# A change to a kernel

A Trainium2 kernel in raw Bass. Each change is traced through the code before it is run; then its result is given, and at the end why.

## The inputs

From the reference program:

~~~python
D_MODEL = 2048
BATCH = 1
SEQ = 512
DEPTH = 1
DEC_BATCH = 1
DEC_SEQ = 64
PAST_LEN = 128
CHUNK = 64
N_META = 16
HEAD_DIM = 64
MIX_WIDTH = D_MODEL
FOX_WIDTH = MIX_WIDTH // 2
SWA_WIDTH = MIX_WIDTH - FOX_WIDTH
N_FOX_HEADS = FOX_WIDTH // HEAD_DIM
N_SWA_HEADS = SWA_WIDTH // HEAD_DIM
N_SWA_KV = N_SWA_HEADS // 4
SWA_GROUP = N_SWA_HEADS // N_SWA_KV
SWA_KV_WIDTH = N_SWA_KV * HEAD_DIM
WINDOW = 128
WINDOW_CHUNKS = WINDOW // CHUNK
N_BUCKETS = 32
MAX_DISTANCE = 128
Q_BLOCK = 128
ALPHA = (2 * DEPTH) ** 0.25
BETA = (8 * DEPTH) ** -0.25
LN_EPS = 1e-5
NEG = -1e30
SCALE = HEAD_DIM ** -0.5
SPLIT_SIZES = (FOX_WIDTH, FOX_WIDTH, FOX_WIDTH, FOX_WIDTH, N_FOX_HEADS,
               SWA_WIDTH, SWA_KV_WIDTH, SWA_KV_WIDTH, SWA_WIDTH)
IN_COLS = sum(SPLIT_SIZES)
kernel_name = "hybrid_fox_swa_streaming_step"
_drawn_inputs = setup_inputs
def setup_inputs(seed: int = 0) -> dict:
    key = jax.random.key(seed)
    ks = jax.random.split(key, 16)
    swa_len = min(WINDOW, PAST_LEN)
    f32 = jnp.float32
    return {
        "x_prompt": jax.random.normal(ks[0], (BATCH, SEQ, D_MODEL), f32),
        "x_sample": jax.random.normal(ks[1], (DEC_BATCH, DEC_SEQ, D_MODEL), f32),
        "cache_fox_k": jax.random.normal(ks[2], (DEPTH, DEC_BATCH, PAST_LEN, N_FOX_HEADS, HEAD_DIM), f32),
        "cache_fox_v": jax.random.normal(ks[3], (DEPTH, DEC_BATCH, PAST_LEN, N_FOX_HEADS, HEAD_DIM), f32),
        "cache_fox_logf": jax.nn.log_sigmoid(2.0 + jax.random.normal(ks[4], (DEPTH, DEC_BATCH, PAST_LEN, N_FOX_HEADS), f32)),
        "cache_swa_k": jax.random.normal(ks[5], (DEPTH, DEC_BATCH, swa_len, N_SWA_KV, HEAD_DIM), f32),
        "cache_swa_v": jax.random.normal(ks[6], (DEPTH, DEC_BATCH, swa_len, N_SWA_KV, HEAD_DIM), f32),
        "meta_tokens": jax.random.normal(ks[7], (N_META, D_MODEL), f32),
        "w_in": jax.random.normal(ks[8], (DEPTH, D_MODEL, IN_COLS), f32) * D_MODEL ** -0.5,
        "b_forget": 2.0 + 0.5 * jax.random.normal(ks[9], (DEPTH, N_FOX_HEADS), f32),
        "swa_sinks": 0.5 * jax.random.normal(ks[10], (DEPTH, N_SWA_HEADS), f32),
        "rel_bias": 0.1 * jax.random.normal(ks[11], (N_BUCKETS, N_SWA_HEADS), f32),
        "w_out": jax.random.normal(ks[12], (DEPTH, MIX_WIDTH, D_MODEL), f32) * (MIX_WIDTH ** -0.5 * BETA),
        "ln_g": 1.0 + 0.05 * jax.random.normal(ks[13], (DEPTH, D_MODEL), f32),
        "ln_b": 0.02 * jax.random.normal(ks[14], (DEPTH, D_MODEL), f32),
    }
def setup_inputs(seed=0):
    import zlib
    import numpy as np
    out = dict(_drawn_inputs(seed))
    spreads = {}
    factors = {'cache_fox_k': 4.382,
     'cache_fox_v': 3.027,
     'cache_fox_logf': 8.0,
     'swa_sinks': 52.661,
     'rel_bias': 24.237,
     'ln_b': 2.793}
    for name, (base, spread) in spreads.items():
        noise = np.random.default_rng([zlib.crc32(name.encode()), seed]).standard_normal(out[name].shape)
        drawn = base * np.exp(spread * noise) if base else spread * noise
        out[name] = __import__('jax').numpy.asarray(drawn.astype(out[name].dtype))
    for name, factor in factors.items():
        out[name] = (out[name] * factor).astype(out[name].dtype)
    return out
~~~

## The kernel

This version passes the check below. Parts that the changes do not touch are left out, as marked.

~~~python
from contextlib import ExitStack
import numpy as np
import concourse.bass as bass
from concourse import mybir
F32 = mybir.dt.float32
F32R = mybir.dt.float32r
ALU = mybir.AluOpType
ACT = mybir.ActivationFunctionType
AX = mybir.AxisListType.X
P = 128
D_MODEL = 2048
SEQ, DEC_SEQ, PAST, N_META = 512, 64, 128, 16
HD, CHUNK = 64, 64
N_HEADS = 16
WINDOW = 128
N_BUCKETS, MAX_DISTANCE = 32, 128
SCALE = HD ** -0.5
ALPHA = 2.0 ** 0.25
LN_EPS = 1e-5
NEG = -1e30
KO = D_MODEL // P
TOK = N_META + SEQ + DEC_SEQ
NQ = SEQ + DEC_SEQ
NEW = N_META + SEQ
C_LEN = NEW + PAST + DEC_SEQ
C_SAMPLE = NEW
KEYS = NEW + DEC_SEQ + PAST
FOX_PAIRS = SWA_PAIRS = N_HEADS // 2
PAIRS = FOX_PAIRS + SWA_PAIRS
KV_SETS = FOX_PAIRS + 2
PROJ_TILES = 4 * FOX_PAIRS + 2 * 2 + 2 * SWA_PAIRS
NT = D_MODEL // 512
OUT_TILES = 4 * NT
W_TILES = PROJ_TILES + OUT_TILES
W_LEN = KO * P
X_CUTS = [0, 1, 2, 4, 6, 8, 10, 12, 14, 16]
X_PARTS = len(X_CUTS) - 1
MT = 5
NORM_CUTS = 4
REL = 384
SLOTS = 2
STEPS = 8
CACHED_AT = 3 * STEPS + 2
SUMS_AT = 2 * STEPS + 2
GATES_TURNED_AT = 3 * STEPS + 3
GROUPS = 4
OUT_STEPS = KO * MT // GROUPS
TILE_STEPS = OUT_STEPS // 4
QTILE = [3, 2, 1, 0, 4]
V_NEW, V_CACHE = 5, 6
def t5_bucket(rel):
    half, exact = N_BUCKETS // 2, N_BUCKETS // 4
    n = abs(rel)
    if n >= exact:
        j = 0
        while j < half - exact - 1 and n * n >= exact * exact * 2 ** (j + 1):
            j += 1
        n = exact + j
    return n + (half if rel > 0 else 0)
def bias_runs():
    buckets = [t5_bucket(i - 255) for i in range(REL)]
    cuts = [0] + [i for i in range(1, REL) if buckets[i] != buckets[i - 1]] + [REL]
    return [(a, b, buckets[a]) for a, b in zip(cuts, cuts[1:])]
class Values:
    META, NEW_KEYS, CACHED = 0, 5, 6
    @staticmethod
    def blocks():
        return ([(0, N_META)] + [(N_META + P * j, P) for j in range(3)], [(N_META + 3 * P, P), (NEW, DEC_SEQ)])
    @staticmethod
    def copies():
        return (P, 1, 3, 0, 1), (P, 4, 1, 1, 0), (DEC_SEQ, V_NEW, 1, 1, 1)
class Fox(Values):
    PIECES = 6
    @staticmethod
    def base(g):
        return 6 * g
    @staticmethod
    def first(i):
        return i + 1 if i else 0
    @staticmethod
    def keys(tile):
        return N_META + P * (tile + 1) if tile < 4 else PAST + DEC_SEQ
    @staticmethod
    def score_pieces(tile):
        return [(0, 272), (272, 528)] if tile == 3 else [(0, Fox.keys(tile))]
    @staticmethod
    def turned_blocks(tile):
        if tile == 4:
            return [(0, V_NEW), (DEC_SEQ, V_CACHE)]
        return [(N_META + P * j, j + 1) for j in range(tile + 1)]
    @staticmethod
    def meta(tile):
        return tile < 4
class Swa(Values):
    PIECES = 5
    @staticmethod
    def base(g):
        return 5 * g + FOX_PAIRS
    @staticmethod
    def first(i):
        return i
    @staticmethod
    def keys(tile):
        return {0: N_META + P, 4: PAST + DEC_SEQ}.get(tile, 2 * P)
    @staticmethod
    def score_pieces(tile):
        return [(0, Swa.keys(tile))]
    @staticmethod
    def turned_blocks(tile):
        if tile == 4:
            return [(0, V_NEW), (DEC_SEQ, V_CACHE)]
        if tile == 0:
            return [(N_META, 1)]
        return [(0, tile), (P, tile + 1)]
    @staticmethod
    def meta(tile):
        return tile == 0
    @staticmethod
    def bias_parts(tile):
        if tile == 4:
            return [(0, DEC_SEQ, PAST), (DEC_SEQ, PAST, 0)]
        return [(0, Swa.keys(tile), 2 * P - Swa.keys(tile))]
class Stretch:
    def __init__(self, tiles, n0, own=None, pair=None, kv=None, kind=None, g=None, kvs=None,
# ... lines 125 to 135 left out
        value = [x + 5 if final else min(x + 7, self.steps - 1) for x in score]
        self.score_at, self.turn_at, self.value_at = score, turn, value
        self.out_at = None if kind is None or keep else value[-1] + 2
        self.before_at = 0 if final else 2
# ... lines 140 to 144 left out
    def at(self, plan, s):
        return [i for i in range(5) if self.kind and plan[i] == s]
    def bank(self, k, h):
        return 2 + h if self.first and k == 1 else h
    def score_out(self, ps, head, piece, n):
        return ps[:, 5, 2 * P * head:2 * P * head + n] if self.final else ps[:, 2 + head + 2 * piece, 0:n]
    def scores_of_both(self, ps, a, b):
        if self.final:
            return ps[:, 5, :].rearrange("p (h n) -> p h n", h=2)[:, :, a:b]
        return ps[:, 2:4, a:b]
    def turn_out(self, ps, head, j):
        if self.final:
            return ps[:, 6, (2 * head + j) * P:(2 * head + j + 1) * P]
        return ps[:, 4 + head, j * P:(j + 1) * P]
    def turned_of_both(self, ps, n):
        both = ps[:, 6, :].rearrange("p (h n) -> p h n", h=2) if self.final else ps[:, 4:6, :]
        return both[:, :, 0:n * P].rearrange("p h (b q) -> p h b q", q=P)
    def turn_meta_out(self, ps, n):
        if self.final:
            return ps[0:2 * N_META, 6, n * P:(n + 1) * P]
        if n == 4:
            return ps[0:2 * N_META, 7, P:2 * P]
        return ps[0:2 * N_META, 4, n * P:(n + 1) * P]
    @staticmethod
    def value_bank_before(tile):
        return 6 if tile < 4 else 7
    def value_bank(self, tile):
        if self.final:
            return 7 if tile < 4 else 5
        return self.value_bank_before(tile)
def build(nc, xT, w_all, w_ff, b_f, lf_cache, k_cache, v_cache, sinks, rel, keep_k, keep_v,
          x_p, x_s, ln_g, ln_b, y_p, y_s, fkT, fvT, lf_out, skT, svT, kept_k, kept_v):
    ctx = ExitStack()
    with ctx:
        place = [(nc.sbuf_base + 63) // 64 * 64]
        def sb(name, shape, dt, at=None):
            size = int(np.prod(shape[1:])) * 4
            if at is None:
                at = place[0]
                place[0] += (size + 31) // 32 * 32
            return nc.alloc_sbuf_tensor_at(name, shape, dt, offset=at)
        def sem(name):
            return ctx.enter_context(nc.semaphore(name))
# ... lines 188 to 191 left out
        LOW = SEQ + 2 * DEC_SEQ
# ... lines 193 to 216 left out
        v_nat = sb("v_nat", [P, 7, P], F32)
        tb = sb("tb", [P, SLOTS, 2, N_META + SEQ], F32)
        tb_meta = sb("tb_meta", [P, SLOTS, 2 * N_META], F32)
        pts = [sb("pt0", [P, 2, 4, P], F32), sb("pt1", [P, 2, 3, P], F32)]
        cbc_at = place[0]
        cbc = sb("cbc", [P, 2, C_LEN], F32)
        bias = sb("bias", [P, 2, 2 * P], F32, at=cbc_at)
        ident = sb("ident", [P, P], F32)
        causal = sb("causal", [P, P], F32, at=spare_at + 2688)
        assert place[0] <= nc.sbuf_usable_end, place[0]
        neg_max, total, recip, sink_exp = (small[:, 6 * i:6 * i + 6].rearrange("p (a b) -> p a b", b=2)
                                           for i in range(4))
        sink_pair, neg_sink, own_meta = (small[:, 24 + 2 * i:26 + 2 * i] for i in range(3))
        wff_parts = sb("wff_parts", [P, KO, 3, N_HEADS], F32R, at=cbc_at + TOK * 4)
        wff = pts[1][:, 0, 0:2, :].rearrange("p a (b c) -> p (a b) c", c=N_HEADS)
        bias_rows, relT, lfc = pts[0][0:16, 0, 0:3, :], pts[0][0:16, 1, 0, 0:32], pts[0][0:16, 1, 1, :]
        bias_rows = bias_rows.rearrange("p a b -> p (a b)")
        gates_at = stage_at + PAIRS // 2 * TOK * 4
        gate_terms = sb("gate_terms", [N_HEADS, 5, TOK], F32, at=gates_at)
        z, e, u1, wk, az = (gate_terms[:, i, :] for i in range(5))
        cT = sb("cT", [N_HEADS, C_LEN], F32, at=gates_at + 5 * TOK * 4)
        ones = cbc[0:16, 0, 0:TOK]
        lfT = kT[0:16, :]
        more_at, norm_at = attention_at, attention_at + 4 * 4 * W_LEN
        wh += [sb(f"wh{2 + i}", [P, W_LEN], F32R, at=more_at + 2 * i * 4 * W_LEN) for i in range(2)]
        wl += [sb(f"wl{2 + i}", [P, W_LEN], F32R, at=more_at + (2 * i + 1) * 4 * W_LEN) for i in range(2)]
        stats = sb("stats", [P, MT, NT, 6], F32, at=norm_at)
        moments = sb("moments", [P, MT, 2], F32, at=norm_at + 512)
        rstd = sb("rstd", [P, 2, MT], F32, at=norm_at + 576)
        eps = sb("eps", [P, 1], F32, at=norm_at + 640)
        sample_high = sb("sample_high", [P, 512], F32, at=norm_at + 704)
        gain = sb("gain", [P, D_MODEL], F32, at=w_raw_at)
        shift = sb("shift", [P, D_MODEL], F32, at=w_raw_at + 4 * W_LEN)
        ps = ctx.enter_context(nc.psum_tensor("ps", [P, 8, 512], F32))
        T_BANK, O_BANK = 4, 6
        c_rows = nc.dram_tensor("c_rows", [N_HEADS, C_LEN], F32, kind="Internal").ap()
        rel_rows = nc.dram_tensor("rel_rows", [N_HEADS, REL], F32, kind="Internal").ap()
        rel_copies = nc.dram_tensor("rel_copies", [N_HEADS, P, REL], F32, kind="Internal").ap()
        x_loaded = [sem(f"x_loaded{i}") for i in range(X_PARTS)]
        wff_loaded, small_loaded = sem("wff_loaded"), sem("small_loaded")
        wff_high, wff_low = sem("wff_high"), sem("wff_low")
        w_part_loaded = [sem(f"w_part_loaded{i}") for i in range(6)]
        w_quarter_high, w_quarter_low = sem("w_quarter_high"), sem("w_quarter_low")
        w_loaded = [sem("w_loaded0"), sem("w_loaded1")]
        x_high, x_low = sem("x_high"), sem("x_low")
        w_high, w_low = sem("w_high"), sem("w_low")
        projected = [sem("projected0"), sem("projected1")]
        evacuated = [sem("evacuated0"), sem("evacuated1")]
        gates_joined = sem("gates_joined")
        gates_summed, gate_step, gate_exp = sem("gates_summed"), sem("gate_step"), sem("gate_exp")
        c_ready, c_stored, cq_turned, cq_ready = (sem(n) for n in ("c_ready", "c_stored", "cq_turned", "cq_ready"))
        lf_stored = sem("lf_stored")
        bias_made, bias_stored, bias_copied = sem("bias_made"), sem("bias_stored"), sem("bias_copied")
        constants, ones_made, own_made = sem("constants"), sem("ones_made"), sem("own_made")
        zeros, bias_masked = sem("zeros"), sem("bias_masked")
        row_terms_loaded = sem("row_terms_loaded")
        k_cached, v_cached = sem("k_cached"), sem("v_cached")
        q_high, k_high, k_doubled, k_split = (sem(n) for n in ("q_high", "k_high", "k_doubled", "k_split"))
        kc_high, kc_split = sem("kc_high"), sem("kc_split")
        k_stored, v_stored, kept_stored = sem("k_stored"), sem("v_stored"), sem("kept_stored")
        pair_terms = sem("pair_terms")
        silu_tanh = sem("silu_tanh")
        scored, score_read, masked, max_ready = sem("scored"), sem("score_read"), sem("masked"), sem("max_ready")
        max_raw, exp_done, sink_done, total_done, recip_done, scaled = (
            sem(n) for n in ("max_raw", "exp_done", "sink_done", "total_done", "recip_done", "scaled"))
        turned, turned_read = sem("turned"), sem("turned_read")
        valued, gated = sem("valued"), sem("gated")
        v_turned, v_ready = sem("v_turned"), sem("v_ready")
        mix_high, mix_low = sem("mix_high"), sem("mix_low")
        x_passed = sem("x_passed")
        rows_loaded, norm_loaded = [sem(f"rows_loaded{m}") for m in range(MT)], sem("norm_loaded")
        out_tile_done = sem("out_tile_done")
        out_summed, residual, stat_done = sem("out_summed"), sem("residual"), sem("stat_done")
        moments_ready, root_ready, rstd_ready, eps_ready, centred, normed = (
            sem(n) for n in ("moments_ready", "root_ready", "rstd_ready", "eps_ready", "centred", "normed"))
        sample_joined, sample_added = sem("sample_joined"), sem("sample_added")
        y_stored = sem("y_stored")
        pool_passed = sem("pool_passed")
        def whole(engine, run):
            run(Stretch("vgqk", 0, own=Fox, pair=0, kv=0, first=True))
            with engine.Fori(1, FOX_PAIRS) as g:
                run(Stretch("vgqk", 4 * g, own=Fox, pair=g, kv=g, kind=Fox, g=g - 1, kvs=g))
            for m in range(2):
                first, n0 = FOX_PAIRS + 4 * m, 4 * FOX_PAIRS + 10 * m
                run(Stretch("vgqk", n0, own=Swa, pair=first, kv=FOX_PAIRS + m, kind=Swa if m else Fox,
                            g=first - 1, kvs=FOX_PAIRS + m, turn_before=first - 2 if m else None, keep=True))
                with engine.Fori(first + 1, first + (4 if m == 0 else 3)) as g:
                    run(Stretch("gq", 2 * g + (n0 + 2 - 2 * first), own=Swa, pair=g, kind=Swa, g=g - 1,
                                kvs=FOX_PAIRS + m + 1, turn_before=g - 2, keep=True))
            run(Stretch("gq", PROJ_TILES - 2, own=Swa, pair=PAIRS - 1, kind=Swa, g=PAIRS - 2, kvs=KV_SETS,
                        turn_before=PAIRS - 3, keep=True, last=True))
            run(Stretch("", PROJ_TILES, kind=Swa, g=PAIRS - 1, kvs=KV_SETS, turn_before=PAIRS - 2, final=True))
        def span(kind_of_tile, h):
            if kind_of_tile in "kv":
                return h * (TOK // 2), TOK // 2
            return N_META + h * (NQ // 2), NQ // 2
        opening = [("x", 0), ("w", 0), ("w", 1), ("x", 1), ("x", 2), ("w", 2), ("w", 3), ("x", 3), ("x", 4), ("w", 4),
                   ("w", 5)] + [("x", i) for i in range(5, X_PARTS)]
        def x_part(i):
            return slice(X_CUTS[i], X_CUTS[i + 1])
        def w_part(i):
            first, n = ((0, 1), (1, 1), (2, 2))[i // 2]
            return i % 2, slice(first * (W_LEN // 4), (first + n) * (W_LEN // 4))
        def head_rows(head):
            return slice(HD * head, HD * head + HD)
        def out_split(weights, s):
            t, r = divmod(s, TILE_STEPS)
            if r in (1, 3):
                weights(PROJ_TILES + t + 1, (t + 1) % 2, r // 2, out_free(0, t + 1) if t else None)
        def out_free(nt, q, back=2):
            before, a = divmod(q - back, 4)
            return (out_summed, MT * (nt + before + 1)) if a == 3 else (out_tile_done, 3 * (nt + before) + a + 1)
        def mixed_at(s):
            last = PAIRS - 1
            return [k for k in range(1, PAIRS) if s == (k - 1 if k < last else 16)]
        last_order = [MT - 1, *range(MT - 1)]
        def last_bank(i):
            return (MT + i) % 8
        def norm_cut(i):
            return slice(i * (D_MODEL // NORM_CUTS), (i + 1) * (D_MODEL // NORM_CUTS))
        def row_range(m):
            return slice(0, P) if m < 4 else slice(P - DEC_SEQ, P)
# ... lines 339 to 352 left out
            def load_weights(n, slot, halves):
                sp.wait_ge(w_high, halves)
                sp.wait_ge(w_low, halves)
                sp.dma_start(w_raw[slot][:], w_all[bass.ds(n, 1)].rearrange("a p n -> p (a n)")
                             ).then_inc(w_loaded[slot], 16)
# ... lines 358 to 374 left out
        def _(pool):
            pool.dma_start(kept_k, keep_k).then_inc(kept_stored, 16)
            pool.dma_start(kept_v, keep_v).then_inc(kept_stored, 16)
            nc.gpsimd.memset(ident[:], 0.0).then_inc(constants, 1)
            nc.gpsimd.memset(causal[:], 0.0).then_inc(constants, 1)
            pool.wait_ge(constants, 2)
            nc.gpsimd.affine_select(out=ident[:], in_=ident[:], compare_op=ALU.not_equal, fill=1.0, base=0,
                                    pattern=[[-1, P]], channel_multiplier=1).then_inc(constants, 1)
            nc.gpsimd.affine_select(out=causal[:], in_=causal[:], compare_op=ALU.is_ge, fill=NEG, base=0,
                                    pattern=[[-1, P]], channel_multiplier=1).then_inc(constants, 1)
            nc.gpsimd.memset(q2[:, 2 * NQ:].bitcast(F32), 0.0).then_inc(zeros, 1)
            nc.gpsimd.memset(pt_meta[:], 0.0).then_inc(zeros, 1)
            nc.gpsimd.memset(v_nat[:, Values.META, :], 0.0).then_inc(zeros, 1)
            nc.gpsimd.memset(v_nat[:, V_NEW, :], 0.0).then_inc(zeros, 1)
            nc.gpsimd.memset(cq[:], 0.0).then_inc(zeros, 1)
            pool.wait_ge(constants, 4)
            pool.wait_ge(zeros, 5)
            nc.gpsimd.memset(k_low[HD:P, 0, :].bitcast(F32), 0.0).then_inc(zeros, 1)
            pool.wait_ge(zeros, 6)
            nc.gpsimd.memset(k_low[0:HD, 1, :].bitcast(F32), 0.0).then_inc(zeros, 1)
            pool.wait_ge(zeros, 7)
            nc.gpsimd.memset(own_meta, 1.0).then_inc(own_made, 1)
            pool.wait_ge(own_made, 1)
            nc.gpsimd.affine_select(out=own_meta, in_=own_meta, compare_op=ALU.is_ge, fill=0.0, base=0,
                                    pattern=[[-N_META, 2]], channel_multiplier=1).then_inc(own_made, 1)
            pool.wait_ge(own_made, 2)
            nc.gpsimd.affine_select(out=own_meta, in_=own_meta, compare_op=ALU.is_ge, fill=0.0, base=N_META - 1,
                                    pattern=[[N_META, 2]], channel_multiplier=-1).then_inc(own_made, 1)
            pool.wait_ge(own_made, 3)
            pool.wait_ge(bias_made, 1)
            pool.dma_start(rel_rows, bias_rows).then_inc(bias_stored, 16)
# ... lines 406 to 410 left out
            def load_bias(g):
                for i, (a, b, lo, hi) in enumerate(((0, CHUNK, 0, 3 * CHUNK), (CHUNK, P, CHUNK, 2 * P))):
                    base = rel_copies[bass.ds(2 * g - 2 * FOX_PAIRS, 2), a, P - 1 - a + lo:P - a + lo]
                    src = bass.AP(tensor=base.tensor, offset=base.offset,
                                  ap=[[REL - 1, b - a], [P * REL, 2], [1, hi - lo]])
                    pool.dma_start(bias[a:b, :, lo:hi], src).then_inc(row_terms_loaded, 16)
            def run(st):
# ... lines 418 to 430 left out
                if st.own is Fox:
# ... lines 432 to 435 left out
                    for head in range(2):
                        pool.dma_start(cbc[:, head, :], c_rows[bass.ds(2 * g + head, 1), :]
                                       .rearrange("a n -> (a n)").partition_broadcast(P)
                                       ).then_inc(row_terms_loaded, 16)
# ... lines 440 to 474 left out
        def _(act):
            def weights_high(n, slot, half, free=None):
                raw = slot % 2
                if half == 0:
                    act.wait_ge(w_loaded[raw], 8 * (n - raw))
                    if free is not None:
                        act.wait_ge(*free)
                a = half * (W_LEN // 2)
                nc.scalar.activation(wh[slot][:, a:a + W_LEN // 2], w_raw[raw][:, a:a + W_LEN // 2],
                                     ACT.Copy).then_inc(w_high, 1)
# ... lines 485 to 517 left out
            def cached_high(st):
                act.wait_ge(k_cached, 16 * st.kv + 16)
                for head in range(2):
                    for to in (head_rows(0), head_rows(1)):
                        ins = nc.scalar.activation(k2[to, head, TOK:], kc[head_rows(head), :], ACT.Copy)
                ins.then_inc(kc_high, 1)
            def probabilities(st, i):
                tile, n = QTILE[i], 5 * st.g + i + 1
                act.wait_ge(max_ready, n)
                for head in range(2):
                    t, nm = tb[:, i % SLOTS, head, 0:st.kind.keys(tile)], neg_max[:, i % 3, head:head + 1]
                    nc.scalar.activation(t, t, ACT.Exp, bias=nm, accum_out=total[:, i % 3, head:head + 1]
                                         ).then_inc(exp_done, 1)
                    if st.kind is Swa:
                        nc.scalar.activation(sink_exp[:, i % 3, head:head + 1], sink_pair[:, head:head + 1], ACT.Exp,
                                             bias=nm).then_inc(sink_done, 1)
            def keep_turned(st, i):
                tile, n = QTILE[i], len(st.kind.turned_blocks(QTILE[i]))
                if i >= 2:
                    act.wait_ge(valued, 5 * st.g + i - 1)
                act.wait_ge(turned, 5 * st.g + i + 1)
                ins = nc.scalar.activation(pts[i % 2][:, :, 0:n, :], st.turned_of_both(ps, n), ACT.Copy)
                if st.kind.meta(tile):
                    ins = nc.scalar.activation(pt_meta[0:2 * N_META, i % 2, :], st.turn_meta_out(ps, n), ACT.Copy)
                ins.then_inc(turned_read, 1)
            def opening_splits(st):
                act.wait_ge(wff_loaded, 16)
                nc.scalar.activation(wff_parts[:, :, 0, :], wff, ACT.Copy).then_inc(wff_high, 1)
                nc.scalar.activation(wff_parts[:, :, 1, :], wff, ACT.Copy).then_inc(wff_high, 1)
                for what, i in opening:
                    if what == "x":
                        act.wait_ge(x_loaded[i], 16)
                        nc.scalar.activation(xh[:, x_part(i), :], x_raw[:, x_part(i), :], ACT.Copy
                                             ).then_inc(x_high, 1)
                    else:
                        slot, a = w_part(i)
                        act.wait_ge(w_part_loaded[i], 16)
                        nc.scalar.activation(wh[slot][:, a], w_raw[slot][:, a], ACT.Copy
                                             ).then_inc(w_quarter_high if i < 2 else w_high, 1)
                gates()
                act.wait_ge(zeros, 7)
                weights_high(2, 0, 0, (projected[1], 1))
                evacuate(st, 0, 0)
                evacuate(st, 0, 1)
                weights_high(2, 0, 1)
                evacuate(st, 1, 0)
            def gates():
                act.wait_ge(gates_summed, 1)
                for h in range(2):
                    half = slice(h * (TOK // 2), (h + 1) * (TOK // 2))
                    ins = nc.scalar.activation(e[:, half], ps[32:48, O_BANK + h, 0:TOK // 2], ACT.Copy)
                ins.then_inc(gates_joined, 1)
                act.wait_ge(gate_step, 2)
                nc.scalar.activation(e, az, ACT.Exp, scale=-1.0).then_inc(gate_exp, 1)
                act.wait_ge(gate_step, 3)
                nc.scalar.activation(az, u1, ACT.Ln).then_inc(gate_exp, 1)
            def mixed_high(ko):
                act.wait_ge(gated, 2 * ko + 2)
                nc.scalar.activation(mix_parts[:, ko, 0:NQ], mixT[:, ko, 0:NQ], ACT.Copy).then_inc(mix_high, 1)
            def run(st):
                if st.first:
                    opening_splits(st)
                for s in range(st.begin, st.end + 1):
                    k, r = divmod(s, STEPS)
                    if r == 4 and k < len(st.tiles):
                        evacuate(st, k, 0)
                    if st.last and s == 15:
                        act.wait_ge(x_passed, 1)
                        mixed_high(0)
                    if r == 0 and 1 <= k <= len(st.tiles):
                        evacuate(st, k - 1, 1)
                    if k < len(st.tiles) and r in (1, 5):
                        n = st.n0 + k
                        weights_high(n + 1, (k + 1) % 2, r // 4,
                                     (projected[1], n))
                    for i in st.at(st.score_at, s - 1):
                        probabilities(st, i)
                    for i in st.at(st.turn_at, s - 1):
                        keep_turned(st, i)
                    if st.kv is not None and s == CACHED_AT:
                        cached_high(st)
                    if st.final:
                        out_split(weights_high, s)
                        for ko in mixed_at(s):
                            mixed_high(ko)
            whole(act, run)
            def join_sample(summed, bank):
                act.wait_ge(out_summed, summed)
                nc.scalar.activation(sample_high[P - DEC_SEQ:, :], ps[0:DEC_SEQ, bank, :], ACT.Copy
                                     ).then_inc(sample_joined, 1)
            act.wait_ge(k_stored, 16 * KV_SETS)
            act.wait_ge(v_stored, 16 * KV_SETS)
            with act.Fori(1, NT - 1) as nt:
                join_sample(MT * nt, MT - 1)
                for q in range(1, 5):
                    for half in range(2):
                        weights_high(PROJ_TILES + 4 * nt + q, q % 4, half, out_free(nt, q))
            for q in range(1, 4):
                for half in range(2):
                    weights_high(W_TILES - 4 + q, q, half, out_free(NT - 1, q, back=4))
            join_sample(MT * (NT - 1), MT - 1)
            act.wait_ge(eps_ready, 1)
            for i, m in enumerate(last_order):
                r = row_range(m)
                if i == 0:
                    act.wait_ge(residual, MT * (NT - 1))
                    join_sample(MT * (NT - 1) + 1, last_bank(i))
                act.wait_ge(moments_ready, i + 1)
                nc.scalar.activation(rstd[r, 0, m:m + 1], moments[r, m, 1:2], ACT.Sqrt,
                                     bias=eps[r, :]).then_inc(root_ready, 1)
        @block.vector
        def _(dve):
            def weights_low(n, slot, half, free=None):
                dve.wait_ge(w_high, 2 * n + half + 1)
                a = slice(half * (W_LEN // 2), (half + 1) * (W_LEN // 2))
                nc.vector.tensor_tensor(wl[slot][:, a], w_raw[slot % 2][:, a], wh[slot][:, a].bitcast(F32),
                                        ALU.subtract).then_inc(w_low, 1)
            def silu(st, k, h):
                dve.wait_ge(silu_tanh, 2 * st.pair + h + 1)
                nc.vector.scalar_tensor_tensor(out=at_pair(st.pair, h * (NQ // 2), NQ // 2), in0=g_tmp[:],
                                               scalar=1.0, in1=ps[:, st.bank(k, h), 0:NQ // 2], op0=ALU.add,
                                               op1=ALU.mult).then_inc(evacuated[h], 1)
            def low_parts(st, k, h):
                first, width = span(st.tiles[k], h)
                if st.tiles[k] == "q":
                    first -= N_META
                    for head in range(2):
# ... lines 645 to 655 left out
            def keys_low(keys, head, columns):
                r = head_rows(head)
                return nc.vector.tensor_tensor(k_low[r, head, columns], keys[r, :],
                                               k2[r, head, columns].bitcast(F32), ALU.subtract)
            def at_pair(g, first, width):
                return mixT[:, bass.ds(g, 1), first:first + width].rearrange("p a n -> p (a n)")
            def read_out(st, k, h):
                if st.tiles[k] == "g":
                    silu(st, k, h)
                elif st.tiles[k] in "qk":
                    low_parts(st, k, h)
            def pair_constants(st):
                if st.kind is Fox:
                    nc.vector.tensor_copy(cqp[:, 0:4, :], cq[:, 0:4, bass.ds(2 * st.g, 2)]).then_inc(pair_terms, 1)
                    nc.vector.tensor_copy(cqp[:, 4, :], cq[:, 4, bass.ds(2 * st.g, 2)]).then_inc(pair_terms, 1)
                else:
                    src = sink[:, bass.ds(2 * st.g - 2 * FOX_PAIRS, 2)]
                    nc.vector.tensor_copy(sink_pair, src).then_inc(pair_terms, 1)
                    nc.vector.tensor_scalar(neg_sink, src, -1.0, None, ALU.mult).then_inc(pair_terms, 1)
                dve.wait_ge(pair_terms, 2 * st.g + 2)
            def scores(st, i):
                tile, n = QTILE[i], 5 * st.g + i + 1
                rows_ = tb[:, i % SLOTS, :, :]
                keys = st.kind.keys(tile)
                base = st.kind.base(st.g) + st.kind.first(i)
# ... lines 681 to 685 left out
                for piece, (a, b) in enumerate(pieces):
                    dve.wait_ge(scored, base + piece + 1)
                    if st.kind is Fox:
                        c0 = a + (C_SAMPLE if tile == 4 else 0)
                        for head in range(2):
                            ins = nc.vector.scalar_tensor_tensor(
                                out=rows_[:, head, a:b], in0=st.score_out(ps, head, piece, b - a),
                                scalar=cqp[:, i, head:head + 1], in1=cbc[:, head, c0:c0 + b - a], op0=ALU.add,
                                op1=ALU.subtract)
                    else:
# ... lines 696 to 702 left out
                if st.kind is Fox:
# ... lines 704 to 707 left out
                    dve.wait_ge(masked, n)
                    nc.vector.tensor_reduce(nm, rows_[:, :, 0:keys], AX, ALU.max, negate=True).then_inc(max_ready, 1)
                else:
                    nc.vector.tensor_reduce(nm, rows_[:, :, 0:keys], AX, ALU.max, negate=True).then_inc(max_raw, 1)
                    dve.wait_ge(max_raw, n - 5 * FOX_PAIRS)
                    nc.vector.tensor_tensor(nm, nm, neg_sink, ALU.min).then_inc(max_ready, 1)
            def reciprocals(st, i):
                n = 5 * st.g + i + 1
                t, rc = total[:, i % 3, :], recip[:, i % 3, :]
                dve.wait_ge(exp_done, 2 * n)
                if st.kind is Swa:
                    dve.wait_ge(sink_done, 2 * n - 10 * FOX_PAIRS)
                    nc.vector.tensor_tensor(t, t, sink_exp[:, i % 3, :], ALU.add).then_inc(total_done, 1)
                    dve.wait_ge(total_done, n - 5 * FOX_PAIRS)
                nc.vector.reciprocal(rc, t).then_inc(recip_done, 1)
                dve.wait_ge(recip_done, n)
                first = 0
                if st.kind.meta(QTILE[i]):
                    first = N_META
                    nc.vector.tensor_tensor(tb_meta[:, i % SLOTS, :].rearrange("p (h n) -> p h n", h=2),
                                            tb[:, i % SLOTS, :, 0:N_META],
                                            rc.rearrange("p (h o) -> p h o", o=1).broadcast_to([P, 2, N_META]), ALU.mult)
                for head in range(2):
                    row = tb[:, i % SLOTS, head, first:st.kind.keys(QTILE[i])]
                    nc.vector.tensor_scalar(row, row, rc[:, head:head + 1], None, ALU.mult).then_inc(scaled, 1)
            def gate_heads(bank_of, g):
                for i, (tile, first, width) in enumerate(((0, 0, SEQ), (4, SEQ, DEC_SEQ))):
                    dve.wait_ge(valued, 5 * g + 4 + i)
                    m = at_pair(g, first, width)
                    nc.vector.scalar_tensor_tensor(out=m, in0=ps[:, bank_of(tile), 0:width], scalar=0.5, in1=m,
                                                   op0=ALU.mult, op1=ALU.mult).then_inc(gated, 1)
            def keep_values(st):
                dve.wait_ge(v_turned, 2 * st.kv + 1)
                mask = own_meta[0:2 * N_META, :].rearrange("p (h o) -> p h o", o=1).broadcast_to([2 * N_META, 2, HD])
                nc.vector.tensor_tensor(v_nat[0:2 * N_META, Values.META, :].rearrange("p (h c) -> p h c", h=2),
                                        ps[0:2 * N_META, T_BANK, 0:P].rearrange("p (h c) -> p h c", h=2), mask, ALU.mult
                                        ).then_inc(v_ready, 1)
                for rows_, b0, n, bank, j in Values.copies():
                    dve.wait_ge(v_turned, 2 * st.kv + bank + 1)
                    nc.vector.tensor_copy(v_nat[0:rows_, b0:b0 + n, :],
                                          ps[0:rows_, T_BANK + bank, j * P:(j + n) * P]
                                          .rearrange("p (b q) -> p b q", q=P)).then_inc(v_ready, 1)
            def bias_table():
                for a, b, bucket in bias_runs():
                    ins = nc.vector.tensor_copy(bias_rows[:, a:b],
                                                relT[:, bucket:bucket + 1].broadcast_to([16, b - a]))
                ins.then_inc(bias_made, 1)
            def opening_splits(st):
                nc.vector.memset(ones, 1.0).then_inc(ones_made, 1)
                dve.wait_ge(wff_high, 2)
                nc.vector.tensor_tensor(wff_parts[:, :, 2, :], wff, wff_parts[:, :, 0, :].bitcast(F32),
                                        ALU.subtract).then_inc(wff_low, 1)
                for what, i in opening:
                    if what == "x":
                        dve.wait_ge(x_high, i + 1)
                        nc.vector.tensor_tensor(xl[:, x_part(i), :], x_raw[:, x_part(i), :],
                                                xh[:, x_part(i), :].bitcast(F32), ALU.subtract).then_inc(x_low, 1)
                    else:
                        slot, a = w_part(i)
                        if i < 2:
                            dve.wait_ge(w_quarter_high, i + 1)
                        else:
                            dve.wait_ge(w_high, i - 1)
                        nc.vector.tensor_tensor(wl[slot][:, a], w_raw[slot][:, a], wh[slot][:, a].bitcast(F32),
                                                ALU.subtract).then_inc(w_quarter_low if i < 2 else w_low, 1)
                dve.wait_ge(small_loaded, 4 * 16)
                bias_table()
                dve.wait_ge(zeros, 7)
                dve.wait_ge(own_made, 3)
                gate_logs()
                weights_low(2, 0, 0)
                weights_low(2, 0, 1)
                silu(st, 1, 0)
            def gate_logs():
                dve.wait_ge(gates_joined, 1)
                for h in range(2):
                    half = slice(h * (TOK // 2), (h + 1) * (TOK // 2))
                    ins = nc.vector.scalar_tensor_tensor(
                        out=z[:, half], in0=ps[0:16, O_BANK + h, 0:TOK // 2], scalar=bf[:], in1=e[:, half],
                        op0=ALU.add, op1=ALU.add)
                ins.then_inc(gate_step, 1)
                dve.wait_ge(gate_step, 1)
                nc.vector.scalar_tensor_tensor(out=az, in0=z, scalar=-1.0, in1=z, op0=ALU.mult,
                                               op1=ALU.max).then_inc(gate_step, 1)
                dve.wait_ge(gate_exp, 1)
                nc.vector.tensor_scalar(u1, e, 1.0, None, ALU.add).then_inc(gate_step, 1)
                dve.wait_ge(gate_step, 3)
                nc.vector.tensor_scalar(wk, u1, -1.0, 1e-30, ALU.add, ALU.max).then_inc(gate_step, 1)
                dve.wait_ge(gate_step, 4)
                nc.vector.reciprocal(wk, wk).then_inc(gate_step, 1)
            def gate_sums():
                dve.wait_ge(gate_step, 5)
                dve.wait_ge(gate_exp, 2)
                nc.vector.scalar_tensor_tensor(out=wk, in0=az, scalar=1e-30, in1=wk, op0=ALU.max,
                                               op1=ALU.mult).then_inc(gate_step, 1)
                dve.wait_ge(gate_step, 6)
                nc.vector.scalar_tensor_tensor(out=wk, in0=wk, scalar=1.0, in1=e, op0=ALU.min,
# ... lines 805 to 808 left out
                dve.wait_ge(gate_step, 8)
                dve.wait_ge(ones_made, 1)
                for i, (out, src, start) in enumerate((
                        (cT[:, 0:NEW], lfT[:, 0:NEW], 0.0), (cT[:, TOK:], lfc, 0.0),
# ... lines 813 to 818 left out
            def keep_gates():
                dve.wait_ge(cq_turned, 1)
                nc.vector.tensor_copy(cq[:, 0:4, :], ps[:, O_BANK, 0:64].rearrange("p (a b) -> p a b", b=16)
                                      ).then_inc(cq_ready, 1)
                nc.vector.tensor_copy(cq[0:DEC_SEQ, 4, :], ps[0:DEC_SEQ, O_BANK, 64:80]).then_inc(cq_ready, 1)
                dve.wait_ge(cq_ready, 2)
            def mixed_low(ko):
                dve.wait_ge(mix_high, ko + 1)
                for to, first, last in ((LOW, 0, SEQ), (NQ, SEQ, NQ)):
                    ins = nc.vector.tensor_tensor(mix_parts[:, ko, to:to + last - first], mixT[:, ko, first:last],
                                                  mix_parts[:, ko, first:last].bitcast(F32), ALU.subtract)
                ins.then_inc(mix_low, 1)
# ... lines 831 to 870 left out
            def at_column_tile(m, nt):
                return rows[row_range(m), m, bass.ds(nt * 512, 512)]
# ... lines 873 to 885 left out
            def row_stats(nt, i, m):
                dve.wait_ge(residual, MT * nt + i + 1)
                out = stats[row_range(m), m, bass.ds(nt, 1), :].rearrange("p a b -> p (a b)")
                nc.vector.bn_stats(out, at_column_tile(m, nt)).then_inc(stat_done, 1)
            def split_low(t, slot):
                for half in range(2):
                    weights_low(PROJ_TILES + t, slot, half)
# ... lines 893 to 907 left out
            for i, m in enumerate(last_order):
                r = row_range(m)
                add_residual(NT - 1, i, m, last_bank(i))
                row_stats(NT - 1, i, m)
                dve.wait_ge(stat_done, MT * (NT - 1) + i + 1)
                nc.vector.bn_aggr(moments[r, m, :], stats[r, m, :, :].rearrange("p a b -> p (a b)")
                                  ).then_inc(moments_ready, 1)
                dve.wait_ge(norm_loaded, 32)
                dve.wait_ge(moments_ready, i + 1)
                for j in range(NORM_CUTS):
                    c = norm_cut(j)
                    nc.vector.scalar_tensor_tensor(out=rows[r, m, c], in0=rows[r, m, c], scalar=moments[r, m, 0:1],
                                                   in1=gain[r, c], op0=ALU.subtract,
                                                   op1=ALU.mult).then_inc(centred, 1)
                    if j == 0:
                        dve.wait_ge(root_ready, i + 1)
                        nc.vector.reciprocal(rstd[r, 1, m:m + 1], rstd[r, 0, m:m + 1]).then_inc(rstd_ready, 1)
                dve.wait_ge(rstd_ready, i + 1)
                for j in range(NORM_CUTS):
                    c = norm_cut(j)
                    dve.wait_ge(centred, NORM_CUTS * i + j + 1)
                    nc.vector.scalar_tensor_tensor(out=rows[r, m, c], in0=rows[r, m, c], scalar=rstd[r, 1, m:m + 1],
                                                   in1=shift[r, c], op0=ALU.mult, op1=ALU.add).then_inc(normed, 1)
        @block.tensor
        def _(pe):
            def project(st, k, h, quarter):
                n = st.n0 + k
                if quarter == 0:
                    pe.wait_ge(evacuated[h], 1 if st.first and k == 2 else n)
                if h == 0 and quarter % 2 == 0:
                    pe.wait_ge(w_low, 2 * n + quarter // 2 + 1)
                products(st, k, h, range(4 * quarter, 4 * quarter + 4))
            def products(st, k, h, chunks):
                first, width = span(st.tiles[k], h)
                for ko in chunks:
                    w = slice(ko * P, (ko + 1) * P)
                    for i, (a, b) in enumerate(((wh, xh), (wh, xl), (wl, xh))):
                        ins = nc.tensor.matmul(ps[:, st.bank(k, h), 0:width], a[k % 2][:, w],
                                               b[:, ko, first:first + width],
                                               start=(ko == 0 and i == 0), stop=(ko == KO - 1 and i == 2))
                    if ko == KO - 1:
                        ins.then_inc(projected[h], 1)
                    elif st.last and k == 1 and h == 1 and ko == 3:
                        ins.then_inc(x_passed, 1)
            def opening_products(st):
                def ahead(i):
                    if i > X_PARTS - 3:
                        return ()
                    return range(x_part(i).start, KO if i == X_PARTS - 3 else x_part(i).stop)
                pe.wait_ge(wff_low, 1)
                for i in range(X_PARTS):
                    pe.wait_ge(x_low, i + 1 if i < X_PARTS - 3 else X_PARTS)
                    if i == X_PARTS - 1:
                        pe.wait_ge(constants, 4)
                        pe.wait_ge(zeros, 7)
                    chunks = range(x_part(i).start, x_part(i).stop)
                    for ko in ahead(i):
                        w = wff_parts[:, ko, :, :].rearrange("p a b -> p (a b)")
                        for h in range(2):
                            half = slice(h * (TOK // 2), (h + 1) * (TOK // 2))
                            for x in (xh, xl):
                                ins = nc.tensor.matmul(ps[0:48, O_BANK + h, 0:TOK // 2], w, x[:, ko, half],
                                                       start=(ko == 0 and x is xh), stop=(ko == KO - 1 and x is xl))
                    if i == X_PARTS - 3:
                        ins.then_inc(gates_summed, 1)
                    for k in range(2):
                        if chunks.start == 0:
                            pe.wait_ge(w_quarter_low, k + 1)
                        elif chunks.start % 4 == 0 and chunks.start <= KO // 2:
                            pe.wait_ge(w_low, 2 * (chunks.start // 8) + k + 1)
                        if k == 0 or i < X_PARTS - 2:
                            for h in range(2):
                                products(st, k, h, chunks)
                for h in range(2):
                    products(st, 1, h, range(x_part(X_PARTS - 2).start, KO))
            def turn_gates():
                pe.wait_ge(c_ready, 3)
                for index in range(5):
                    tile = QTILE[index]
                    first, q = (N_META + P * tile, P) if tile < 4 else (NEW, DEC_SEQ)
                    ins = nc.tensor.transpose(ps[0:q, O_BANK, 16 * index:16 * index + 16], cT[:, first:first + q],
                                              ident[0:16, 0:16])
                ins.then_inc(cq_turned, 1)
            def score(st, i):
                tile = QTILE[i]
                if i == 0:
                    for h in range(2):
                        pe.wait_ge(evacuated[h], st.n0)
                if tile == 4:
                    pe.wait_ge(kc_split, st.kvs)
                    pieces = [(NEW, KEYS)]
                elif st.kind is Swa and tile:
                    pieces = [(N_META + P * (tile - 1), N_META + P * (tile + 1))]
                else:
                    pieces = st.kind.score_pieces(tile)
                for piece, (a, b) in enumerate(pieces):
                    p = st.kind.first(i) + piece
                    if piece:
# ... lines 1006 to 1008 left out
                    for head in range(2):
# ... lines 1010 to 1013 left out
                        out = st.score_out(ps, head, piece, b - a)
                        nc.tensor.matmul(out, queries, k2[:, head, a:b], start=True, stop=False)
                        ins = nc.tensor.matmul(out, queries, k_low[:, head, a:b], start=False, stop=True)
                    ins.then_inc(scored, 1)
            def turn(st, i):
# ... lines 1019 to 1026 left out
                for head in range(2):
                    pe.wait_ge(scaled, 2 * n + head + 1)
                    for j, (first, _) in enumerate(blocks):
                        ins = nc.tensor.transpose(st.turn_out(ps, head, j), tb[:, i % SLOTS, head, first:first + P],
                                                  ident[:])
                if st.kind.meta(tile):
                    ins = nc.tensor.transpose(st.turn_meta_out(ps, len(blocks)), tb_meta[:, i % SLOTS, :], ident[:])
                ins.then_inc(turned, 1)
            def values(st, i):
# ... lines 1036 to 1048 left out
                for j, (moving, block_) in enumerate(blocks):
                    for head in range(2):
                        ins = nc.tensor.matmul(ps[head_rows(head), st.value_bank(tile), first:first + q],
                                               v_nat[:, block_, HD * head:HD * head + HD], moving[:, head, 0:q],
                                               start=(j == 0), stop=(j == len(blocks) - 1))
                ins.then_inc(valued, 1)
            def turn_values(st):
                for h in range(2):
                    pe.wait_ge(evacuated[h], st.n0 + 1)
                if st.kind:
                    pe.wait_ge(turned_read, 5 * st.g + 5)
                    pe.wait_ge(gated, 2 * st.g + (0 if st.keep else 2))
                for bank, blocks in enumerate(Values.blocks()):
                    for j, (first, w) in enumerate(blocks):
                        src = v_twice[:] if w == N_META else vT[:, first:first + w]
                        ins = nc.tensor.transpose(ps[0:src.shape[1], T_BANK + bank, j * P:(j + 1) * P], src, ident[:])
                    ins.then_inc(v_turned, 1)
            def out_group(tile, slot, ko, m, bank):
# ... lines 1067 to 1074 left out
                for i, (a, b) in enumerate(products):
                    ins = nc.tensor.matmul(ps[:, bank, :], a, b[slot][:, w], start=(ko == 0 and i == 0),
                                           stop=(ko == KO - 1 and i == len(products) - 1))
                return ins
            def out_chunk_waits(t, ko):
                if ko % 2 == 0:
                    pe.wait_ge(w_low, 2 * PROJ_TILES + 2 * t + ko % 4 // 2 + 1)
                pe.wait_ge(mix_low, ko + 1)
# ... lines 1083 to 1099 left out
            def run(st):
                if st.first:
                    opening_products(st)
                for s in range(st.begin, st.end):
                    k, r = divmod(s, STEPS)
                    for i in st.at(st.value_at, s):
                        values(st, i)
                    for i in st.at(st.turn_at, s):
                        turn(st, i)
                    for i in st.at(st.score_at, s):
# ... lines 1110 to 1139 left out
def head_columns():
    fox = list(range(N_HEADS))
    group = N_HEADS // 4
    swa = [8 * m + group * e + p for m in range(2) for p in range(4) for e in range(2)]
    return fox, swa
def kernel(x_prompt, x_sample, cache_fox_k, cache_fox_v, cache_fox_logf, cache_swa_k, cache_swa_v,
# ... lines 1146 to 1153 left out
    def columns(first, heads):
        return np.concatenate([np.arange(first + HD * h, first + HD * h + HD) for h in heads])
# ... lines 1156 to 1175 left out
    def cached_keys(c):
        return c.transpose(1, 2, 0).reshape(-1, P, PAST)
    def cached_values(c):
        return c.reshape(PAST, -1, P).transpose(1, 0, 2)
# ... lines 1180 to 1203 left out
    for name, a in arrays.items():
        ins[f"in_{name}"] = np.ascontiguousarray(a)
        args[name] = nc.dram_tensor(f"in_{name}", a.shape, F32, kind="ExternalInput").ap()
    for name, shape in outputs.items():
        args[name] = nc.dram_tensor(f"out_{name}", shape, F32, kind="ExternalOutput").ap()
# ... lines 1209 to 1211 left out
    def split(a, heads):
        a = a.T.reshape(1, 1, TOK, heads, HD)
        return a[:, :, :NEW], a[:, :, NEW:]
# ... lines 1215 to 1226 left out
~~~

## The check

Each version is built for the chip and then run in the instruction-level simulator with its race detector on. The run must end, and the outputs must be finite and agree with the reference within bounds. A version can fail by a data race, a semaphore race, a deadlock, NaN or inf, wrong values, a read of memory that it has not written, or a refusal by the build. The simulator fills memory that was never written with NaN and refuses most reads of bytes that still belong to an earlier tile.

## Change 1, to the kernel above

~~~diff
--- before.py
+++ after.py
@@ -19,6 +19,7 @@
 LN_EPS = 1e-5
 NEG = -1e30
 KO = D_MODEL // P
+WARM = 6
 TOK = N_META + SEQ + DEC_SEQ
 NQ = SEQ + DEC_SEQ
 NEW = N_META + SEQ
@@ -267,7 +268,7 @@
         c_ready, c_stored, cq_turned, cq_ready = (sem(n) for n in ("c_ready", "c_stored", "cq_turned", "cq_ready"))
         lf_stored = sem("lf_stored")
         bias_made, bias_stored, bias_copied = sem("bias_made"), sem("bias_stored"), sem("bias_copied")
-        constants, ones_made, own_made = sem("constants"), sem("ones_made"), sem("own_made")
+        warm_ready, constants, ones_made, own_made = sem("warm_ready"), sem("constants"), sem("ones_made"), sem("own_made")
         zeros, bias_masked = sem("zeros"), sem("bias_masked")
         row_terms_loaded = sem("row_terms_loaded")
         k_cached, v_cached = sem("k_cached"), sem("v_cached")
@@ -590,10 +591,10 @@
                         n = st.n0 + k
                         weights_high(n + 1, (k + 1) % 2, r // 4,
                                      (projected[1], n))
+                    for i in st.at(st.turn_at, s - 1):
+                        keep_turned(st, i)
                     for i in st.at(st.score_at, s - 1):
                         probabilities(st, i)
-                    for i in st.at(st.turn_at, s - 1):
-                        keep_turned(st, i)
                     if st.kv is not None and s == CACHED_AT:
                         cached_high(st)
                     if st.final:
@@ -753,6 +754,7 @@
                                                 relT[:, bucket:bucket + 1].broadcast_to([16, b - a]))
                 ins.then_inc(bias_made, 1)
             def opening_splits(st):
+                nc.vector.memset(cbc[:, 1, 0:4 * P], 0.0).then_inc(warm_ready, 1)
                 nc.vector.memset(ones, 1.0).then_inc(ones_made, 1)
                 dve.wait_ge(wff_high, 2)
                 nc.vector.tensor_tensor(wff_parts[:, :, 2, :], wff, wff_parts[:, :, 0, :].bitcast(F32),
@@ -954,6 +956,9 @@
                     if i > X_PARTS - 3:
                         return ()
                     return range(x_part(i).start, KO if i == X_PARTS - 3 else x_part(i).stop)
+                pe.wait_ge(warm_ready, 1)
+                for _ in range(WARM):
+                    nc.tensor.matmul(ps[:, T_BANK, 0:2 * P], cbc[:, 1, 0:P], cbc[:, 1, P:3 * P], start=True, stop=True)
                 pe.wait_ge(wff_low, 1)
                 for i in range(X_PARTS):
                     pe.wait_ge(x_low, i + 1 if i < X_PARTS - 3 else X_PARTS)
~~~

### Trace

1. Hunks in order.
   - `WARM = 6`: a new constant, used only as a loop count.
   - `warm_ready`: one new semaphore.
   - ACT `run`: `keep_turned` now precedes `probabilities` within a step. This touches `turned`, `valued`, `max_ready`, `exp_done`, `pts`, `tb` and `pt_meta`.
   - DVE `opening_splits`: a new first instruction, `memset(cbc[:, 1, 0:4 * P], 0.0)`, increments `warm_ready`.
   - PE `opening_products`: waits `warm_ready` >= 1, then issues six matmuls from `cbc[:, 1, 0:P]` and `cbc[:, 1, P:3 * P]` into `ps[:, T_BANK, 0:2 * P]`, bank 4.

2. Semaphore use. `warm_ready` gets one increment, attached to the memset, and has one wait, at 1. `run(Stretch(..., first=True))` is called once and outside a Fori, so both run once. No other increment exists under that name. The printed semaphores number under the 256 on the core, of which some are reserved.

3. Operand legality. Both operands are F32 SBUF on 128 partitions. The stationary has 128 columns and the moving 256, and the output is 256 fp32, or 1024 bytes, inside one 2 KiB bank. The memset is the producer of columns 0..511, and the matmuls read 0..383, so nothing unwritten is read while those bytes stay as memset left them.

4. Does bank 4 collide with another engine? Opening products use banks 0 to 3 through `bank(k, h)`, and the gate products use `O_BANK + h`, 6 and 7. The first printed reader of bank 4 is `keep_values`, behind `v_turned`, which PE increments after these matmuls. The Trainium skill's PSUM page says matmuls complete in program order and PSUM writes land in issue order. No accumulation group is open in bank 4, so the `start=True` clears harm nothing. This place is closed by `dve.wait_ge(v_turned, 2 * st.kv + 1)`.

5. Does the ACT swap make a cycle? At step s, ACT handles turn index j and score index i, both planned for s-1. `keep_turned(j)` waits `turned` from PE's turn at s-1. That turn waits `scaled`, which comes from `reciprocals(j)`, which waits `exp_done` of j. The exponentials of j were issued at its earlier score step, as a turn follows its score. On PE, `turn` is issued before `score` in a step, so `turned` does not need `scored` of i. The plan arrays and DVE's `run` are left out, but the earlier PE order already made DVE serve j before it could receive i's scores from that step. The buffers differ too: `probabilities` writes `tb`, while `keep_turned` reads PSUM and writes `pts` and `pt_meta`. Each semaphore's own increment order is unchanged. The printed lines give no cycle.

6. Who else owns the bytes of `cbc[:, 1, 0:512]`? `C_LEN` = 528 + 128 + 64 = 720, so row 1 starts 2880 bytes after `cbc_at`. The memset covers offsets 2880 to 4928, and the matmuls read 2880 to 4416. `ones` is `cbc[0:16, 0, 0:TOK]`, offsets 0 to 2368, so it is disjoint. `wff_parts` is placed at `cbc_at + TOK * 4` = 2368, with 16 x 3 x 16 x 4 = 3072 bytes, so it spans 2368 to 5440. The warm region lies wholly inside `wff_parts`.

7. What orders the first writers of `wff_parts` against the warm accesses? ACT's first lines are `act.wait_ge(wff_loaded, 16)`, then `activation(wff_parts[:, :, 0, :], wff, ACT.Copy)` and the same into part 1. `wff_loaded` reports a DMA into `wff`, which is a view of `pts[1]`; nothing in the diff makes ACT or that DMA wait for `warm_ready`. Each ko row is 192 bytes from 2368, and ko = 3 starts at 2944, inside the region. Thus the DVE memset and the ACT copies write the same bytes with no edge. DVE's `wait_ge(wff_high, 2)` comes after its memset and does not hold ACT back.

8. What about PE's reads? PE waits `warm_ready`, reads offsets 2880 to 4416, and only then waits `wff_low`. ACT may write parts 0 and 1 while the six matmuls read. That is a second unordered pair. DVE's write of part 2 after `wff_high` is also not ordered behind the PE reads, since no matmul in the warm loop increments anything. The engines are independent, as the Trainium skill's architecture page says, and synchronise only through semaphores.

9. Would the values fail first? The warm result is never read. If the memset lands early, `wff_parts` is fully rewritten before PE's real products, so numbers may well be right. A late memset would zero gate weights. Either way the missing edges exist on every schedule.

10. Forecast: the `wff_parts` overlap is the certain fault, DVE memset against ACT copies and PE warm reads against ACT and DVE writes. The swap and bank 4 raise nothing. The race detector should stop on this SBUF data race in the opening.

Verdict before the run: it fails with a data race (chance of passing: 4 in 100).

### Result

The version read memory that it had not written, or went out of bounds.

~~~text
RuntimeError: Attempt to read data for sbuf tensor cbc_80 (id: 37) accessed memory that's potentially conflicting with
  - wff_parts_84 (line 186, 
~~~

## Trying a fix

Step 8 found it, on step 6's arithmetic: the cut message's read of `cbc_80` is PE's warm read, and `wff_parts_84` owns those bytes (186 is the line of `alloc_sbuf_tensor_at`). Operands need shared-free bytes; row 0 below 2368, already held for `ones`, supplies them.

~~~diff
--- before.py
+++ after.py
@@ -269,5 +269,5 @@
         lf_stored = sem("lf_stored")
         bias_made, bias_stored, bias_copied = sem("bias_made"), sem("bias_stored"), sem("bias_copied")
-        warm_ready, constants, ones_made, own_made = sem("warm_ready"), sem("constants"), sem("ones_made"), sem("own_made")
+        constants, ones_made, own_made = sem("constants"), sem("ones_made"), sem("own_made")
         zeros, bias_masked = sem("zeros"), sem("bias_masked")
         row_terms_loaded = sem("row_terms_loaded")
@@ -755,6 +755,5 @@
                 ins.then_inc(bias_made, 1)
             def opening_splits(st):
-                nc.vector.memset(cbc[:, 1, 0:4 * P], 0.0).then_inc(warm_ready, 1)
-                nc.vector.memset(ones, 1.0).then_inc(ones_made, 1)
+                nc.vector.memset(cbc[:, 0, 0:TOK], 1.0).then_inc(ones_made, 1)
                 dve.wait_ge(wff_high, 2)
                 nc.vector.tensor_tensor(wff_parts[:, :, 2, :], wff, wff_parts[:, :, 0, :].bitcast(F32),
@@ -957,7 +956,7 @@
                         return ()
                     return range(x_part(i).start, KO if i == X_PARTS - 3 else x_part(i).stop)
-                pe.wait_ge(warm_ready, 1)
+                pe.wait_ge(ones_made, 1)
                 for _ in range(WARM):
-                    nc.tensor.matmul(ps[:, T_BANK, 0:2 * P], cbc[:, 1, 0:P], cbc[:, 1, P:3 * P], start=True, stop=True)
+                    nc.tensor.matmul(ps[:, T_BANK, 0:2 * P], cbc[:, 0, 0:P], cbc[:, 0, P:3 * P], start=True, stop=True)
                 pe.wait_ge(wff_low, 1)
                 for i in range(X_PARTS):
~~~

One memset now fills offsets 0 to 2368 on all partitions, ending where `wff_parts` begins, and PE reads 0 to 1536 behind `ones_made`. `ones` keeps its value 1.0, and nothing rewrites it before the gate sums. The six matmuls precede `gates_summed`, so later loads of `cbc` likely follow them. The remaining risk is a left-out alias on partitions 16 to 127, or a fault in the ACT reorder that the first stop hid. Chance of passing: 86 in 100.

The patched version passed the check.

The run confirms that the read of `cbc_80` is gone and no race shows, with the ACT reorder kept; the patched version was not run on a chip. The patch cures the fault. It gives up the zero operands and the separate `warm_ready`. "already held for `ones`" holds on partitions 0 to 15 alone. The bytes are not free of sharing either: `bias` is placed over offsets 0 to 2048, and the patch rests on its first load, whose call is left out, coming after the warm reads. That nothing in the left-out lines rewrites `ones` before the gate sums, that left-out tensors stay clear of partitions 16 to 127, and that later loads of `cbc` follow the matmuls, were guesses.

## Why change 1 failed

The deciding rule comes from the check and the message: most reads of bytes that at that time belong to another tensor are refused, a matmul operand's among them, whether or not the result is used. The overlap comes from the code. Before the change the first printed use of `cbc` was `ones`, which ends exactly where `wff_parts` begins, so the two could be live together in the opening.

On a chip the reported read is harmless, since the product in bank 4 is never used. The same overlap leaves the memset unordered with ACT's copies, and the Trainium skill's big-picture page calls unsynchronised access to the same memory a real hazard: a late memset would zero gate weights. Being DVE's first instruction while ACT waits for a DMA makes that improbable, and it was not run.

The trace in hindsight. Steps 6 to 8 reached the overlap and the missing edges, and step 8 had the failing read: "ACT may write parts 0 and 1 while the six matmuls read." Step 10 went wrong: "The race detector should stop on this SBUF data race." It took for granted that the race report comes first and never tested the other printed rule, the refusal of a read of bytes that belong to another tensor.

Step 3 left the point open with "while those bytes stay as memset left them", and no later step tested it against that rule. The reads use the name `cbc`, the ACT copies the name `wff_parts`, and PE waits only on `warm_ready`. That showed a possible read under the wrong owner before the run.

The second pair in step 8 is the same overlap, and the patched version does not have it. That version keeps the ACT swap and the use of bank 4, in line with steps 4 and 5.

To carry over. When a warm-up borrows part of a buffer that has another tensor placed over it by `at=`, compute both byte ranges. If they overlap and the alias's writer is not held back, expect the refused read under the other name as well as the race.
